# A change to a kernel

A Trainium2 kernel in raw Bass. Each change is traced through the code before it is run; then its result is given, and at the end why.

## The inputs

From the reference program:

~~~python
D_MODEL = 1024
BATCH = 1
SEQ = 256
DEPTH = 1
DEC_BATCH = 8
DEC_SEQ = 4
PAST_LEN = 2048
PAGE_SIZE = 128
POOL_WINDOWS = (2, 4, 8, 16)
POOL_GROUPS = 4
POOL_GROUP_DIM = D_MODEL // 8
D_POOL = POOL_GROUPS * POOL_GROUP_DIM
POOL_BUF = 16 - 1
RET_HEADS = 4
RET_DK = D_MODEL // 8
RET_DV = D_MODEL // 4
D_RET_K = RET_HEADS * RET_DK
D_RET_V = RET_HEADS * RET_DV
RET_CHUNK = 128
ROPE_BASE = 10000.0
IN_WIDTHS = (D_POOL, D_RET_K, D_RET_K, D_RET_V, D_RET_V, D_MODEL, D_MODEL)
D_IN = D_POOL + 2 * D_RET_K + 2 * D_RET_V + 2 * D_MODEL
N_EXPERTS = 64
TOP_K = 8
N_GROUPS = 8
TOPK_GROUPS = 4
D_EXPERT = D_MODEL // 4
ROUTED_SCALE = 2.5
N_MOD = 6
EPS = 1e-6
kernel_name = "hybrid_pool_retention_moe_decode_step"
_drawn_inputs = setup_inputs
def setup_inputs(seed: int = 0) -> dict:
    key = jax.random.key(seed)
    ks = jax.random.split(key, 32)
    nrm = jax.random.normal
    f32 = jnp.float32
    inp = {
        "x_prompt": nrm(ks[0], (BATCH, SEQ, D_MODEL), f32),
        "x_sample": nrm(ks[1], (DEC_BATCH, DEC_SEQ, D_MODEL), f32),
        "c_prompt": nrm(ks[2], (BATCH, D_MODEL), f32),
        "c_sample": nrm(ks[3], (DEC_BATCH, D_MODEL), f32),
        "state_pool": nrm(ks[4], (DEPTH, DEC_BATCH, POOL_BUF, D_POOL), f32),
        "state_ret": 0.5 * nrm(ks[5], (DEPTH, DEC_BATCH, RET_HEADS, RET_DK, RET_DV), f32),
        "w_ada": 0.5 * D_MODEL ** -0.5 * nrm(ks[6], (DEPTH, D_MODEL, N_MOD * D_MODEL), f32),
        "b_ada": 0.01 * nrm(ks[7], (DEPTH, N_MOD * D_MODEL), f32),
        "g_norm1": 1.0 + 0.01 * nrm(ks[8], (DEPTH, D_MODEL), f32),
        "w_in": D_MODEL ** -0.5 * nrm(ks[9], (DEPTH, D_MODEL, D_IN), f32),
        "w_pool_group": POOL_GROUP_DIM ** -0.5 * nrm(ks[10], (DEPTH, POOL_GROUPS, POOL_GROUP_DIM, POOL_GROUP_DIM), f32),
        "pool_scale": 1.0 + 0.1 * nrm(ks[11], (DEPTH, D_POOL), f32),
        "w_branch_pool": D_POOL ** -0.5 * nrm(ks[12], (DEPTH, D_POOL, D_MODEL), f32),
        "w_branch_ret": D_RET_V ** -0.5 * nrm(ks[13], (DEPTH, D_RET_V, D_MODEL), f32),
        "w_out": D_MODEL ** -0.5 * nrm(ks[14], (DEPTH, D_MODEL, D_MODEL), f32),
        "g_norm2": 1.0 + 0.01 * nrm(ks[15], (DEPTH, D_MODEL), f32),
        "w_router": D_MODEL ** -0.5 * nrm(ks[16], (DEPTH, D_MODEL, N_EXPERTS), f32),
        "b_router": 0.01 * nrm(ks[17], (DEPTH, N_EXPERTS), f32),
        "w_exp_gate": D_MODEL ** -0.5 * nrm(ks[18], (DEPTH, N_EXPERTS, D_MODEL, D_EXPERT), f32),
        "w_exp_up": D_MODEL ** -0.5 * nrm(ks[19], (DEPTH, N_EXPERTS, D_MODEL, D_EXPERT), f32),
        "w_exp_down": D_EXPERT ** -0.5 * nrm(ks[20], (DEPTH, N_EXPERTS, D_EXPERT, D_MODEL), f32),
        "w_sh_gate": D_MODEL ** -0.5 * nrm(ks[21], (DEPTH, D_MODEL, D_EXPERT), f32),
        "w_sh_up": D_MODEL ** -0.5 * nrm(ks[22], (DEPTH, D_MODEL, D_EXPERT), f32),
        "w_sh_down": D_EXPERT ** -0.5 * nrm(ks[23], (DEPTH, D_EXPERT, D_MODEL), f32),
        "g_final": 1.0 + 0.01 * nrm(ks[24], (D_MODEL,), f32),
    }
    return inp
def setup_inputs(seed=0):
    import zlib
    import numpy as np
    out = dict(_drawn_inputs(seed))
    spreads = {}
    factors = {}
    for name, (base, spread) in spreads.items():
        noise = np.random.default_rng([zlib.crc32(name.encode()), seed]).standard_normal(out[name].shape)
        drawn = base * np.exp(spread * noise) if base else spread * noise
        out[name] = __import__('jax').numpy.asarray(drawn.astype(out[name].dtype))
    for name, factor in factors.items():
        out[name] = (out[name] * factor).astype(out[name].dtype)
    return out
~~~

## The kernel

This version passes the check below. Parts that the changes do not touch are left out, as marked.

~~~python
from contextlib import ExitStack
import numpy as np
import concourse.bass as bass
from concourse import mybir
ALU = mybir.AluOpType
ACT = mybir.ActivationFunctionType
F32 = mybir.dt.float32
F32R = mybir.dt.float32r
I32 = mybir.dt.int32
AX_X = mybir.AxisListType.X
P = 128
D = 1024
KD = D // P
SEQ, DEC_B, DEC_L = 256, 8, 4
NS = DEC_B * DEC_L
T = SEQ + NS
TOK = [(0, P), (P, P), (SEQ, NS)]
PAST = 2048
WINDOWS = (2, 4, 8, 16)
PB = 15
G = 4
DV = 256
CHUNK = 128
NMOD = 6
NSEQ = 1 + DEC_B
E = 64
NG, EG = 8, 8
DE = 256
SCALE_OUT = 2.5
EPS = 1e-6
BC = 512
RING = 3
LOW = -1e30
C_ID, C_SWAP, C_ONES = 0, P, 2 * P
C_COS = 3 * P
C_SIN = C_COS + T
C_INTRA = C_SIN + T
C_QDEC = C_INTRA + G * P
C_INTRAS = C_QDEC + G * (CHUNK + NS)
C_ICNT = C_INTRAS + G * NS
C_KDEC = C_ICNT + G * 16
C_KDECS = C_KDEC + G
C_ROWB = C_KDECS + G
C_UP = C_ROWB + DEC_B
C_SLOT = C_UP + P
C_ENUM = C_SLOT + 64
C_OVER = C_ENUM + 1
C_FULL = C_OVER + 40
C_QUAD = C_FULL + 4
C_TWO = C_QUAD + 9
NC_COLS = C_TWO + 64
C = 64
KEY0 = 1000.0
MAX_OVER = 36
NCH = E + 40
MIN_Q, MAX_Q = E // 4, (E + MAX_OVER) // 4
Z_U, Z_Q, Z_K, Z_G, Z_A, Z_B = 0, 4, 8, 12, 20, 28
NZ = 36
V_ADA, V_G1, V_G2, V_GF, V_PS = 0, 48, 56, 64, 72
NV = 76
def log_decays():
    f = np.float32
    return np.log(f(1.0) - np.power(f(2.0), f(-5.0) - np.arange(G, dtype=f))).astype(f)
def shape_constants():
# ... lines 65 to 70 left out
    pos = np.concatenate([np.arange(SEQ), np.tile(PAST + np.arange(DEC_L), DEC_B)]).astype(f)
# ... lines 72 to 96 left out
    c[:, C_TWO:C_TWO + C] = np.tile(np.eye(C), (2, 1))
    return c.astype(np.float32)
def bcast(ap, at, n):
    wide = ap.unsqueeze(at)
    shape = list(wide.shape)
    shape[at] = n
    return wide.broadcast_to(shape)
def build(nc, consts, x_prompt, x_sample, c_prompt, c_sample, state_pool, state_ret, w_ada, b_ada, g_norm1,
# ... lines 105 to 110 left out
    with ExitStack() as ctx:
        def sb(name, shape):
            return ctx.enter_context(nc.sbuf_tensor(name, shape, F32))
        def sb_r(name, shape):
            return ctx.enter_context(nc.sbuf_tensor(name, shape, F32R))
        def sem(name):
            return ctx.enter_context(nc.semaphore(name))
# ... lines 118 to 130 left out
        def mb(name, shape):
            return mixer.enter_context(nc.sbuf_tensor(name, shape, F32))
        ring = mb("ring", [P, RING, KD * BC])
        S = mb("S", [P, G, DEC_B, DV])
# ... lines 135 to 144 left out
        PC = 4 * 2 * DE
        w_hi = [sb_r(f"w_hi{j}", [P, PC]) for j in range(4)]
        w_lo = [sb_r(f"w_lo{j}", [P, PC]) for j in range(4)]
        raw0 = sb("raw0", [P, PC])
        yh = sb_r("yh", [P, D])
        yl = sb_r("yl", [P, D])
        raw123 = sb("raw123", [P, 3, PC])
        raw = [raw0[:, :]] + [raw123[:, j, :] for j in range(3)]
        xsel = sb_r("xsel", [P, KD, 4, 2 * C])
        hr = sb_r("hr", [P, 2, 2, 4 * C])
# ... lines 155 to 171 left out
        ids = ctx.enter_context(nc.sbuf_tensor("ids", [1, NCH], I32))
        nquads = ctx.enter_context(nc.sbuf_tensor("nquads", [1, 1], I32))
        routing = ExitStack()
        rwork = routing.enter_context(nc.sbuf_tensor("rwork", [P, 1800], F32))
# ... lines 176 to 188 left out
        LP, LS = SEQ + PB, DEC_L + PB
        PW = G * LP + G * DEC_B * LS
# ... lines 191 to 198 left out
        bank = [ctx.enter_context(nc.psum_tensor(f"bank{i}", [P, 512], F32)) for i in range(8)]
        ready = [sem(f"ready{i}") for i in range(8)]
        free = [sem(f"free{i}") for i in range(8)]
        class Tiles:
            def __init__(self):
                self.n = 0
            def take(self, k=1):
                a = self.n
                self.n += k
                return a if k == 1 else range(a, a + k)
        def bk(ringno, n):
            return ringno * 4 + n % 4
        def fill_wait(pe, r, n, more=0):
            if isinstance(more, int) and n + 4 * more < 4:
                return
            pe.wait_ge(free[bk(r, n)], n // 4 + more)
        def read_wait(eng, r, n, more=0):
            eng.wait_ge(ready[bk(r, n)], n // 4 + 1 + more)
        def drain_wait(eng, r, n, more=0):
            eng.wait_ge(free[bk(r, n)], n // 4 + 1 + more)
        Z, Y = Tiles(), Tiles()
# ... lines 220 to 250 left out
        Z_END, Y_END = Z.n, Y.n
        mready = [sem(f"mready{i}") for i in range(8)]
        mfree = [sem(f"mfree{i}") for i in range(8)]
        M = Tiles()
# ... lines 255 to 267 left out
        M_TURN = 32
# ... lines 269 to 284 left out
        def m_fill_wait(pe, n, more=0):
            if n >= 8:
                pe.wait_ge(mfree[n % 8], n // 8 + more)
        def m_read_wait(eng, n, more=0):
            eng.wait_ge(mready[n % 8], n // 8 + 1 + more)
        def m_drain_wait(eng, n, more=0):
            eng.wait_ge(mfree[n % 8], n // 8 + 1 + more)
        ld = {k: sem(f"loaded_{k}") for k in ("consts", "x", "small", "pool", "state", "wpg", "router")}
        ring_in = [sem(f"ring_in{i}") for i in range(RING)]
        stored = sem("stored")
        S_ = {}
        for name in ("eps", "arow_t", "xT_sq", "h1", "rot", "qd_s", "pm", "kbl", "osq", "sig_ab", "silu_g",
                     "gated", "merged", "x1_sq", "h2", "router_set", "x2_sq", "yT", "gates_s", "yh_s", "sg_s", "xh_s", "xs_hi", "hh_s", "hl_s", "w_used", "y_staged",
                     "hi_done", "lo_done", "lo_pool",
                     "sel_s", "no_s", "chunks_s", "tables_s", "oh_s", "ohg_s", "zero_s"):
            S_[name] = sem(name)
        dve_chain = sem("dve_chain")
        N_ADA_A, N_UQK, N_V, N_FM, N_ADA_B = 4, 3, 2, 6, 8
# ... lines 303 to 318 left out
        def slot(n):
            return n % RING
        def wblk(n):
            return ring[:, slot(n), :].rearrange("p (k c) -> p k c", k=KD)
        def arrived(pe, n, more=0):
            pe.wait_ge(ring_in[slot(n)], 16 * (n // RING + 1) + more)
        def cols(w, c0):
            return w.rearrange("(k p) c -> p k c", p=P)[:, :, bass.ds(c0, BC)]
        win, wada = w_in[0], w_ada[0]
        raw_in = [sem(f"raw_in{j}") for j in range(4)]
        shared_in = [sem(f"shared_in{j}") for j in range(3)]
        loads = [16 if i % 6 >= 4 else 32 for i in range(12)]
        PER_TURN = sum(loads[i] for i in range(0, 12, 4))
        def piece_loaded(eng, i, q):
            v = (i // 12) * PER_TURN + sum(loads[j] for j in range(i % 4, i % 12 + 1, 4))
            eng.wait_ge(raw_in[i % 4], q * PER_TURN + v)
        def gate_up_rows(ap):
            return ap.rearrange("p (k f) -> p k f", k=4)
        def by_chunk(ap):
            return ap.rearrange("p f (j s) -> p f j s", j=2)
        def down_rows(ap):
            return ap.rearrange("p (f d) -> p f d", f=2)
        rat = [0]
        def part(n):
            rat[0] += n
            return rwork[:, rat[0] - n:rat[0]]
        def by_token(n):
            return part(3 * n).rearrange("p (t e) -> p t e", t=3)
# ... lines 347 to 357 left out
        N_FRONT_STORES = 1 + 2 + 1 + G
        block = ctx.enter_context(nc.Block())
        def load_turns(eng):
            eng.wait_ge(S_["chunks_s"], 1)
            return eng.value_load(nquads[0:1, 0:1], min_val=MIN_Q, max_val=MAX_Q)
        @block.sync
        def _(sp):
# ... lines 365 to 372 left out
            def used(n):
                read_wait(sp, *last_fill[n])
            def stream(n, src):
                if n >= RING:
                    used(n - RING)
                sp.dma_start(wblk(n), src).then_inc(ring_in[slot(n)], 16)
            def load_gate_up(dst, wg, wu, half, arrive):
                for m, w in enumerate((wg, wu)):
                    sp.dma_start(gate_up_rows(dst)[:, :, m * DE:(m + 1) * DE], w[:, 4 * half:4 * half + 4, :])\
                      .then_inc(arrive, 16)
            def routed(e):
                return (w_exp_gate[0, bass.ds(e, 1)].rearrange("a (k p) f -> p (a k) f", p=P),
                        w_exp_up[0, bass.ds(e, 1)].rearrange("a (k p) f -> p (a k) f", p=P),
                        w_exp_down[0, bass.ds(e, 1)].rearrange("a (f p) d -> p (a f) d", p=P))
            for j in range(N_ADA_A):
                stream(j, cols(wada, BC * j))
            sp.dma_start(prow, state_pool[0].rearrange("b r c -> (b r) c")).then_inc(ld["pool"], 16)
            for j in range(N_UQK + N_V):
                stream(n_uqk + j, cols(win, BC * j))
# ... lines 392 to 401 left out
            used(n_bp - RING)
            sp.dma_start(ring[:, slot(n_bp), :].rearrange("p (k c) -> p k c", k=G),
                         w_branch_pool[0].rearrange("(k p) c -> p k c", p=P)).then_inc(ring_in[slot(n_bp)], 16)
            for n in z_tail:
                drain_wait(sp, 0, n)
            sp.dma_start(new_pool_prompt[0, 0], ptail[0:PB, 0, :]).then_inc(stored, 16)
            sp.dma_start(new_pool_sample[0, :, PB - DEC_L:PB, :],
                         ptail[0:NS, 1, :]).then_inc(stored, 16)
            for j in range(2):
                stream(n_br + j, cols(w_branch_ret[0], BC * j))
            read_wait(sp, 0, z_o[-1][1])
            read_wait(sp, 1, y_ss[-1][3])
            for h in range(2):
                load_gate_up(raw[1 + h], w_sh_gate[0].rearrange("(k p) f -> p k f", p=P),
                             w_sh_up[0].rearrange("(k p) f -> p k f", p=P), h, shared_in[h])
            sp.dma_start(down_rows(raw[3]), w_sh_down[0].rearrange("(f p) d -> p f d", p=P)).then_inc(shared_in[2], 16)
            for j in range(2):
                stream(n_wo + j, cols(w_out[0], BC * j))
            drain_wait(sp, 1, y_s1[G - 1])
            sp.dma_start(new_ret_prompt[0, 0].rearrange("h d e -> d h e"), SP0[:, :, :]).then_inc(stored, 16)
            for h in range(G):
                for n in y_ss[h]:
                    drain_wait(sp, 1, n)
                sp.dma_start(new_ret_sample[0, :, h].rearrange("b d e -> d b e"), S[:, h, :, :]).then_inc(stored, 16)
            sp.wait_ge(stored, 16 * N_FRONT_STORES)
            for i in range(4):
                if i == 1:
                    m_read_wait(sp, m_sgu[3])
                if i == 3:
                    m_read_wait(sp, m_sd[-1])
                load_gate_up(raw[i], *routed(i // 2)[0:2], i % 2, raw_in[i])
            turns = load_turns(sp)
            with sp.Fori(0, turns) as q:
                experts = [routed(sp.value_load(ids[0:1, bass.ds(q * 4 + c, 1)], min_val=0, max_val=E - 1))
                           for c in range(6)]
                for s in range(2):
                    for j in range(2):
                        i = 6 * s + 4 + j
                        sp.wait_ge(S_["lo_done"], q * 8 + (4 * s + j + 1))
                        sp.dma_start(down_rows(raw[i % 4]), experts[2 * s + j][2]).then_inc(raw_in[i % 4], 16)
                    for j in range(2):
                        for h in range(2):
                            i = 6 * s + 6 + 2 * j + h
                            if j == 0:
                                sp.wait_ge(S_["lo_done"], q * 8 + (4 * s + 2 + h + 1))
                            else:
                                sp.wait_ge(S_["lo_pool"], q * 4 + (2 * s + h + 1))
                            load_gate_up(raw[i % 4], *experts[2 * s + 2 + j][0:2], h, raw_in[i % 4])
            sp.wait_ge(S_["y_staged"], 6)
            sp.dma_start(y_prompt[0].rearrange("(t p) d -> p t d", p=P), ystage[:, 0:2, :]).then_inc(stored, 16)
            sp.dma_start(y_sample.rearrange("b l d -> (b l) d"), ystage[0:NS, 2, :]).then_inc(stored, 16)
            sp.wait_ge(stored, 16 * (N_FRONT_STORES + 2))
        @block.tensor
        def _(pe):
            def done(ins, r, n):
                ins.then_inc(ready[bk(r, n)], 1)
            def out(r, n):
                return bank[bk(r, n)]
            def sums(r, n, rows, arrive=None):
                fill_wait(pe, r, n)
                for k, row in enumerate(rows):
                    if arrive is not None:
                        pe.wait_ge(arrive, k + 1)
                    last = pe.matmul(out(r, n)[:, 0:T], ones, row, start=(k == 0), stop=(k == len(rows) - 1))
                done(last, r, n)
            def ada(n0, z, y):
                fill_wait(pe, 1, y)
                def turn(j):
                    drain_wait(pe, 0, z[j])
                    for f in range(4):
                        c = (4 * j + f) * NSEQ
                        last = pe.transpose(out(1, y)[:, c:c + NSEQ], arow[:, j % 2, f * P:(f + 1) * P],
                                            ident[0:NSEQ, 0:NSEQ])
                    return last
                for j in range(len(z)):
                    arrived(pe, n0 + j)
                    fill_wait(pe, 0, z[j])
                    for k in range(KD):
                        last = pe.matmul(out(0, z[j])[0:NSEQ, :], cT[:, k, :], wblk(n0 + j)[:, k, :],
                                         start=(k == 0), stop=(k == KD - 1))
                    done(last, 0, z[j])
                    if j > 0:
                        turn(j - 1).then_inc(S_["arow_t"], 1)
                done(turn(len(z) - 1), 1, y)
            def feature_major(z0, w, srcT, kt=KD, nf=4, more=0, arrive=None):
                for f in range(nf):
                    fill_wait(pe, 0, z0 + f, more)
                    for k in range(kt):
                        if arrive is not None and f == 0:
                            pe.wait_ge(arrive, k + 1)
                        last = pe.matmul(out(0, z0 + f)[:, 0:T], w[:, k, f * P:(f + 1) * P], srcT[:, k, :],
                                         start=(k == 0), stop=(k == kt - 1))
                    done(last, 0, z0 + f)
# ... lines 495 to 512 left out
            for j in range(N_UQK):
                arrived(pe, n_uqk + j)
                feature_major(z_uqk[4 * j], wblk(n_uqk + j), hT, arrive=S_["h1"] if j == 0 else None)
            for j in range(8):
                fill_wait(pe, 0, z_swap[j])
                drain_wait(pe, 0, z_uqk[4 + j])
                done(pe.matmul(out(0, z_swap[j])[:, 0:T], swap, zT[:, Z_Q + j, :], start=True, stop=True), 0, z_swap[j])
            for j in range(N_V):
                arrived(pe, n_v + j)
                for t, (t0, w) in enumerate(TOK):
# ... lines 523 to 527 left out
                    done(last, 0, n)
            pe.wait_ge(ld["pool"], 16)
            fill_wait(pe, 0, z_pool)
            for g in range(G):
# ... lines 532 to 560 left out
            def scores(h):
                n = y_sc[h]
                fill_wait(pe, 1, n)
                for t, (t0, w) in enumerate(TOK):
                    last = pe.matmul(out(1, n)[0:w, t0:t0 + w], zT[:, Z_K + h, t0:t0 + w], zT[:, Z_Q + h, t0:t0 + w],
                                     start=True, stop=True)
                done(last, 1, n)
            def state_step(n, h, c):
                fill_wait(pe, 1, n)
                done(pe.matmul(out(1, n)[:, 0:DV], ktok[:, c, h * P:(h + 1) * P], v[:, c, h * DV:(h + 1) * DV],
                               start=True, stop=True), 1, n)
            def head_sums(h):
                pe.wait_ge(S_["osq"], h + 1)
                sums(1, y_hn[h], [hT[:, 4 + 2 * (h % 2) + et, :] for et in range(2)])
# ... lines 575 to 631 left out
            def filled(ins, n):
                ins.then_inc(mready[n % 8], 1)
            def mout(n):
                return bank[n % 8]
# ... lines 636 to 646 left out
            for i, (m, f) in enumerate([(0, 0), (0, 1), (1, 0), (1, 1)]):
                m_fill_wait(pe, m_sgu[i])
                for k in range(KD):
                    c0 = m * DE + f * P
                    last = pe.matmul(mout(m_sgu[i])[:, 0:T], gate_up_rows(raw[1 + k // 4])[:, k % 4, c0:c0 + P],
                                     hT[:, k, :], start=(k == 0), stop=(k == KD - 1))
                filled(last, m_sgu[i])
# ... lines 654 to 656 left out
            for t, (t0, w) in enumerate(TOK):
                for b in range(t + 1):
                    last = pe.matmul(mout(m_rank)[0:w, t * E:(t + 1) * E], (up if b == t else ones)[0:TOK[b][1], 0:w],
                                     sel[0:TOK[b][1], b, :], start=(b == 0), stop=(b == t))
            filled(last, m_rank)
# ... lines 662 to 677 left out
            for k in range(KD):
                m_fill_wait(pe, m_sd[k])
                for f in range(2):
                    last = pe.matmul(mout(m_sd[k])[:, 0:T], down_rows(raw[3])[:, f, k * P:(k + 1) * P], hidS[:, f, :],
                                     start=(f == 0), stop=(f == 1))
                filled(last, m_sd[k])
# ... lines 684 to 690 left out
            for n, rows in ((m_keyc, keyT), (m_gatec, gateT)):
                m_fill_wait(pe, n)
                for t, (t0, w) in enumerate(TOK):
                    w = 2 * NS if t == 2 and n == m_keyc else w
                    o = mout(n)[0:w, t * NCH:(t + 1) * NCH]
                    last = pe.matmul(o, rows[:, t0:t0 + w], selc[:, :], start=True, stop=(n != m_keyc))
                    if n == m_keyc:
                        last = pe.matmul(o, ones[0:E, 0:w], selb[:, :], start=False, stop=True)
                filled(last, n)
            def gather(n, c, more=0):
                m_fill_wait(pe, n, more)
                for k in range(2):
                    f0 = (2 * c + k) * P
                    o = mout(n)[:, k * 4 * C:(k + 1) * 4 * C]
                    for t in range(2):
                        pe.matmul(o, xh[:, t, f0:f0 + P], oh[:, t, :], start=(t == 0), stop=False)
                        pe.matmul(o, xl[:, t, f0:f0 + P], oh[:, t, :], start=False, stop=False)
                    last = pe.matmul(o, xs[:, f0:f0 + P], oh[0:2 * NS, 2, :], start=False, stop=True)
                filled(last, n)
            def scatter(n0, buf, more=0):
                for k in range(KD):
                    m_fill_wait(pe, n0 + k, more)
                    pe.matmul(mout(n0 + k)[:, 0:T], yh[:, k * P:(k + 1) * P], pt[buf][:, :], start=True, stop=False)
                    filled(pe.matmul(mout(n0 + k)[:, 0:T], yl[:, k * P:(k + 1) * P], pt[buf][:, :],
                                     start=False, stop=True), n0 + k)
            turns = load_turns(pe)
            for n in m_hx:
                m_drain_wait(pe, n)
            pe.wait_ge(S_["oh_s"], 1)
            for c in range(4):
                gather(m_a0[c], c)
            for n in m_a0:
                m_drain_wait(pe, n)
            pe.wait_ge(S_["zero_s"], 1)
            with pe.Fori(0, turns) as q:
                for s in range(2):
                    more = q * 4
                    if s == 0:
                        for n in m_a:
                            m_drain_wait(pe, n - M_TURN, more)
                    for j in range(2):
                        n = m_gu[s][j]
                        m_fill_wait(pe, n, more)
                        for h in range(2):
                            i = 6 * s + 2 * j + h
                            pe.wait_ge(S_["lo_done"], q * 8 + (4 * s + 2 * j + h + 1))
                            for k in range(4):
                                x = xsel[:, 4 * h + k, 2 * s + j, :]
                                pe.matmul(mout(n)[:, :], x, gate_up_rows(w_hi[i % 4][:, :])[:, k, :],
                                          start=(h == 0 and k == 0), stop=False)
                                last = pe.matmul(mout(n)[:, :], x, gate_up_rows(w_lo[i % 4][:, :])[:, k, :],
                                                 start=False, stop=(h == 1 and k == 3))
                            if h == 0:
                                last.then_inc(S_["w_used"], 1)
                        filled(last, n)
                    def halves(j):
                        m_drain_wait(pe, m_gu[s][j], more)
                        for mf in range(4):
                            c0 = mf * 2 * C + j * C
                            last = pe.matmul(mout(m_b[s])[:, c0:c0 + C], gu[j][:, mf * P:(mf + 1) * P],
                                             cst[:, C_TWO:C_TWO + C], start=True, stop=True)
                        return last
                    m_fill_wait(pe, m_b[s], more)
                    halves(0)
                    m_fill_wait(pe, m_t[s], more)
                    pe.wait_ge(S_["ohg_s"], q * 2 + (s + 1))
                    for t, (t0, w) in enumerate(TOK):
                        last = pe.transpose(mout(m_t[s])[:, t0:t0 + w], ohg[0:w, t, :], ident[0:w, 0:w])
                    filled(last, m_t[s])
                    if s == 1:
                        pe.wait_ge(S_["oh_s"], q + 2)
                        gather(m_a[0], 0, more)
                    filled(halves(1), m_b[s])
                    if s == 1:
                        gather(m_a[1], 1, more)
                        gather(m_a[2], 2, more)
                        gather(m_a[3], 3, more)
                    for n in m_c_before[s]:
                        m_drain_wait(pe, n, more)
                    scatter(m_e[s][0], 1 - s, more)
                    pe.wait_ge(S_["hl_s"], q * 2 + (s + 1))
                    for j in range(2):
                        i = 6 * s + 4 + j
                        pe.wait_ge(S_["lo_pool"], q * 4 + (2 * s + j + 1))
                        for c in range(2):
                            n = m_c[s][c]
                            if j == 0:
                                m_fill_wait(pe, n, more)
                            for f in range(2):
                                wh = down_rows(w_hi[i % 4][:, :])[:, f, c * BC:(c + 1) * BC]
                                wl = down_rows(w_lo[i % 4][:, :])[:, f, c * BC:(c + 1) * BC]
                                high, rest = (hr[:, f, u, j * C:j * C + 2 * C] for u in range(2))
                                pe.matmul(mout(n)[:, :], high, wh, start=(j == 0 and f == 0), stop=False)
                                pe.matmul(mout(n)[:, :], high, wl, start=False, stop=False)
                                last = pe.matmul(mout(n)[:, :], rest, wh, start=False, stop=(j == 1 and f == 1))
                            if j == 1:
                                filled(last, n)
                        if j == 0:
                            last.then_inc(S_["w_used"], 1)
            more = turns * 4
            for n in m_c_before[0]:
                m_drain_wait(pe, n, more)
            scatter(m_el[0], 1, more)
            m_fill_wait(pe, m_nf, more)
            for k in range(KD):
                pe.wait_ge(S_["x2_sq"], k + 1)
                last = pe.matmul(mout(m_nf)[:, 0:T], ones, sq2[:, k, :], start=(k == 0), stop=(k == KD - 1))
            filled(last, m_nf)
            pe.wait_ge(S_["yT"], 1)
            for t, (t0, w) in enumerate(TOK):
                for c in range(2):
                    n = m_y[2 * t + c]
                    m_fill_wait(pe, n, more)
                    for k in range(4):
                        last = pe.transpose(mout(n)[0:w, k * P:(k + 1) * P], hT[:, 4 * c + k, t0:t0 + w], ident)
                    filled(last, n)
        @block.gpsimd
        def _(pool):
            turns = load_turns(pool)
            with pool.Fori(0, turns) as q:
                for s in range(2):
                    for j in range(2):
                        i = 6 * s + 4 + j
                        pool.wait_ge(S_["hi_done"], q * 12 + (i + 1))
                        pool.tensor_tensor(w_lo[i % 4][:, :], raw[i % 4], w_hi[i % 4][:, :].bitcast(F32), ALU.subtract)\
                            .then_inc(S_["lo_pool"], 1)
        @block.scalar
        def _(act):
            def copy(dst, src, **kw):
                return act.activation(dst, src, ACT.Copy, **kw)
            def src(r, n):
                return bank[bk(r, n)]
            def freed(ins, r, n):
                ins.then_inc(free[bk(r, n)], 1)
            def root(r, n, mean_of, dst):
                read_wait(act, r, n)
                act.wait_ge(S_["eps"], 1)
                freed(act.activation(dst, src(r, n)[:, 0:T], ACT.Sqrt, scale=1.0 / mean_of, bias=eps_col[:, 0:1]), r, n)
            def ada_rows(z, turned):
                for j, n in enumerate(z):
                    read_wait(act, 0, n)
                    if j >= 2:
                        act.wait_ge(S_["arow_t"], turned + j - 1)
                    freed(copy(arow[:, j % 2, :], src(0, n)[0:NSEQ, :]), 0, n)
            for k in range(KD):
                read_wait(act, 0, z_x[k])
                freed(copy(xT[:, k, :], src(0, z_x[k])[:, 0:T]), 0, z_x[k])
            root(0, z_n1, D, rstd[:, :])
            ada_rows(z_ara, 0)
            for j in range(12):
                read_wait(act, 0, z_uqk[j])
                if j == 0:
                    act.wait_ge(S_["h1"], KD)
                freed(copy(zT[:, Z_U + j, :], src(0, z_uqk[j])[:, 0:T]), 0, z_uqk[j])
            for j in range(N_V):
                for t, (t0, w) in enumerate(TOK):
                    n = z_v[3 * j + t]
                    read_wait(act, 0, n)
                    freed(copy(v[0:w, t, j * BC:(j + 1) * BC], src(0, n)[0:w, :]), 0, n)
            read_wait(act, 0, z_pool)
            freed(copy(stT[:, :, :].rearrange("p g r -> p (g r)"), src(0, z_pool)[:, 0:480]), 0, z_pool)
            for t, w in enumerate([PB, NS]):
                read_wait(act, 0, z_tail[t])
                freed(copy(ptail[0:w, t, :], src(0, z_tail[t])[0:w, :]), 0, z_tail[t])
# ... lines 855 to 884 left out
            def msrc(n):
                return bank[n % 8]
            def mfreed(ins, n):
                ins.then_inc(mfree[n % 8], 1)
# ... lines 889 to 895 left out
            for t, (t0, w) in enumerate(TOK):
                for c in range(2):
                    n = m_hx[2 * t + c]
                    m_read_wait(act, n)
                    dst = xh[:, t, c * BC:(c + 1) * BC] if t < 2 else xs[0:NS, c * BC:(c + 1) * BC]
                    copy(dst, msrc(n)[0:w, :]).then_inc(S_["yh_s"], 1)
            for k in range(KD):
                m_read_wait(act, m_sd[k])
                mfreed(copy(acc[:, k, :], msrc(m_sd[k])[:, 0:T]), m_sd[k])
            def split_high(i, q=None):
                if q is None:
                    act.wait_ge(raw_in[i], loads[i])
                else:
                    piece_loaded(act, i, q)
                copy(w_hi[i % 4][:, :], raw[i % 4]).then_inc(S_["hi_done"], 1)
            def slots_high(n, c, more=0):
                m_read_wait(act, n, more)
                copy(xsel[:, 2 * c:2 * c + 2, :, 0:C],
                     msrc(n)[:, :].rearrange("p (k j s) -> p k j s", k=2, j=4)).then_inc(S_["xs_hi"], 1)
# ... lines 915 to 917 left out
            for i in range(1, 4):
                split_high(i)
            turns = load_turns(act)
            act.wait_ge(S_["zero_s"], 1)
            with act.Fori(0, turns) as q:
                for s in range(2):
                    more = q * 4
                    def gate_up_out(j):
                        n = m_gu[s][j]
                        m_read_wait(act, n, more)
                        mfreed(copy(gu[j][:, :], msrc(n)[:, :]), n)
# ... lines 929 to 941 left out
                    if s == 1:
                        for c in (1, 2, 3):
                            slots_high(m_a[c], c, more)
                    else:
                        split_high(6 * s + 6, q)
                    split_high(6 * s + 7, q)
# ... lines 948 to 951 left out
                    for c in range(2):
                        n = m_c[s][c]
                        m_read_wait(act, n, more)
                        act.activation(yh[:, c * BC:(c + 1) * BC], msrc(n)[:, :], ACT.Copy, scale=gslot[s][:, 0:1])\
                           .then_inc(S_["yh_s"], 1)
            more = turns * 4
            m_read_wait(act, m_nf, more)
            mfreed(act.activation(rstd[:, :], msrc(m_nf)[:, 0:T], ACT.Sqrt, scale=1.0 / D, bias=eps_col[:, 0:1]), m_nf)
# ... lines 960 to 965 left out
        def _(dve):
            chain = [0]
            def link(ins):
                chain[0] += 1
                ins.then_inc(dve_chain, 1)
                dve.wait_ge(dve_chain, chain[0])
            def src(r, n):
                return bank[bk(r, n)]
            def freed(ins, r, n):
                ins.then_inc(free[bk(r, n)], 1)
            def toks(ap):
                return ap.rearrange("p k (b l) -> p k b l", b=DEC_B)
            def normed(sums_at):
                drain_wait(dve, *sums_at)
                link(dve.reciprocal(rstd[:, :], rstd[:, :]))
                link(dve.tensor_tensor(hT[:, :, :], xT[:, :, :], bcast(rstd[:, :], 1, KD), ALU.mult))
            def modulation_scale(g_at, scale):
                link(dve.scalar_tensor_tensor(gs[:, :, :], modT[:, scale:scale + KD, :], 1.0,
                                              bcast(vecT[:, g_at:g_at + KD], 2, NSEQ), ALU.add, ALU.mult))
            def modulate(shift, modulated):
                hs = toks(hT[:, :, SEQ:T])
                link(dve.tensor_tensor(hs, hs, bcast(gs[:, :, 1:NSEQ], 3, DEC_L), ALU.mult))
                dve.tensor_tensor(hs, hs, bcast(modT[:, shift:shift + KD, 1:NSEQ], 3, DEC_L), ALU.add)
                for k in range(KD):
                    dve.tensor_scalar(hT[:, k, 0:SEQ], hT[:, k, 0:SEQ], gs[:, k, 0:1], modT[:, shift + k, 0:1],
                                      ALU.mult, ALU.add).then_inc(modulated, 1)
            def mod_rows(y, j0, count):
                read_wait(dve, 1, y)
                freed(dve.tensor_tensor(modT[:, j0:j0 + count, :],
                                        src(1, y)[:, 0:count * NSEQ].rearrange("p (j s) -> p j s", s=NSEQ),
                                        bcast(vecT[:, V_ADA + j0:V_ADA + j0 + count], 2, NSEQ), ALU.add), 1, y)
# ... lines 997 to 1048 left out
            for g in range(G):
                sp_, ss_ = views[g % 2]
                u = zT[:, Z_U + g, :]
                link(dve.tensor_tensor(sp_[:, g, PB:PB + 16], sp_[:, g, PB:PB + 16],
                                       cst[:, C_ICNT + 16 * g:C_ICNT + 16 * (g + 1)], ALU.mult))
                dve.tensor_tensor(u[:, 0:16], sp_[:, g, PB:PB + 16], u[:, 0:16], ALU.subtract)
                dve.scalar_tensor_tensor(u[:, 16:SEQ], sp_[:, g, PB + 16:LP], 1.0 / WINDOWS[g], u[:, 16:SEQ],
                                         ALU.mult, ALU.subtract)
                us = u[:, SEQ:T].rearrange("p (b l) -> p b l", b=DEC_B)
                dve.scalar_tensor_tensor(us, ss_[:, g, :, PB:LS], 1.0 / WINDOWS[g], us, ALU.mult, ALU.subtract)\
                   .then_inc(S_["pm"], 1)
            dve.wait_ge(S_["pm"], G)
            for t, (t0, w) in enumerate(TOK):
                read_wait(dve, 0, z_kt[t])
                dst, dec = (ktok[:, t, :], C_KDEC) if t < 2 else (ktoks, C_KDECS)
                last = dve.tensor_tensor(dst.rearrange("p (h d) -> p h d", h=G),
                                         src(0, z_kt[t])[0:w, :].rearrange("p (h d) -> p h d", h=G),
# ... lines 1066 to 1073 left out
            def masked(h):
                n = y_sc[h]
                read_wait(dve, 1, n)
                dve.tensor_tensor(sT[:, h % 2, 0:SEQ].rearrange("p (c q) -> p c q", c=2),
                                  src(1, n)[:, 0:SEQ].rearrange("p (c q) -> p c q", c=2),
                                  bcast(cst[:, C_INTRA + h * P:C_INTRA + (h + 1) * P], 1, 2), ALU.mult)
                freed(dve.tensor_tensor(sT[0:NS, h % 2, SEQ:T], src(1, n)[0:NS, SEQ:T],
                                        cst[0:NS, C_INTRAS + h * NS:C_INTRAS + (h + 1) * NS], ALU.mult), 1, n)
                read_wait(dve, 1, y_s0[h])
                freed(dve.tensor_copy(SP0[:, h, :], src(1, y_s0[h])[:, 0:DV]), 1, y_s0[h])
            def under_gate(h):
                dve.wait_ge(S_["silu_g"], 1)
                drain_wait(dve, 1, y_hn[h])
                u = zT[:, Z_U + h, :]
                link(dve.reciprocal(u, u))
                gg = zT[:, Z_G + 2 * h:Z_G + 2 * h + 2, :]
                link(dve.tensor_tensor(gg, gg, bcast(u, 1, 2), ALU.mult))
                for et in range(2):
                    o = zT[:, (Z_Q, Z_K)[et] + h, :]
                    g_ = zT[:, Z_G + 2 * h + et, :]
                    last = dve.tensor_tensor(g_, g_, o, ALU.mult)
                last.then_inc(S_["gated"], 1)
# ... lines 1096 to 1126 left out
            def residual(z, k, gate, last_sem):
                read_wait(dve, 0, z)
                m = src(0, z)
                tmp = zT[:, 8 + k, SEQ:T]
                dve.scalar_tensor_tensor(xT[:, k, 0:SEQ], m[:, 0:SEQ], modT[:, gate + k, 0:1], xT[:, k, 0:SEQ],
                                         ALU.mult, ALU.add)
                freed(dve.tensor_tensor(tmp.rearrange("p (b l) -> p b l", b=DEC_B),
                                        m[:, SEQ:T].rearrange("p (b l) -> p b l", b=DEC_B),
                                        bcast(modT[:, gate + k, 1:NSEQ], 2, DEC_L), ALU.mult), 0, z)
                drain_wait(dve, 0, z)
                link(dve.tensor_tensor(xT[:, k, SEQ:T], xT[:, k, SEQ:T], tmp, ALU.add))
                dve.tensor_tensor(zT[:, k, :], xT[:, k, :], xT[:, k, :], ALU.mult).then_inc(last_sem, 1)
# ... lines 1139 to 1163 left out
            link(dve.tensor_scalar(gmask, grep[:, :, 0:NG], 1.5 * LOW, None, ALU.is_le))
            link(dve.tensor_scalar(gfill, gmask, 1.0, -LOW, ALU.subtract, ALU.mult))
            by_group = lambda ap: ap.rearrange("p t (g e) -> p (t g) e", g=NG)
            one = lambda ap: bcast(ap.rearrange("p t g -> p (t g)"), 2, EG)
# ... lines 1168 to 1182 left out
            def msrc(n):
                return bank[n % 8]
            def mfreed(ins, n):
                ins.then_inc(mfree[n % 8], 1)
# ... lines 1187 to 1197 left out
            for t, (t0, w) in enumerate(TOK):
                for c in range(2):
# ... lines 1200 to 1202 left out
                    cc = slice(c * BC, (c + 1) * BC)
                    hi, lo = (xh[:, t, cc], xl[:, t, cc]) if t < 2 else (xs[0:NS, cc], xs[NS:2 * NS, cc])
                    mfreed(dve.tensor_tensor(lo, msrc(n)[0:w, :], hi.bitcast(F32), ALU.subtract), n)
            m_read_wait(dve, m_keyT)
            dve.tensor_copy(keyT[:, 0:T], msrc(m_keyT)[0:E, 0:T])
# ... lines 1208 to 1222 left out
            dve.wait_ge(S_["no_s"], 1)
            link(dve.tensor_scalar(later, cst[0:E, C_OVER:C_OVER + 40], e_ob, None, ALU.subtract))
            link(dve.tensor_scalar(right, later, e_no, None, ALU.is_lt))
            link(dve.scalar_tensor_tensor(over, later, 0.0, right, ALU.is_ge, ALU.mult))
# ... lines 1227 to 1239 left out
            for n, dst in ((m_keyc, keyc), (m_gatec, gatec)):
                m_read_wait(dve, n)
                dve.tensor_copy(dst[:, 0:2, :].rearrange("p t c -> p (t c)"), msrc(n)[:, 0:2 * NCH])
                w = 2 * NS if n == m_keyc else NS
                mfreed(dve.tensor_copy(dst[0:w, 2, :], msrc(n)[0:w, 2 * NCH:3 * NCH]), n)
            m_drain_wait(dve, m_keyc)
            m_drain_wait(dve, m_gatec)
            def slots(chunk, before):
                if before is not None:
                    dve.wait_ge(S_["ohg_s"], before)
                four = keyc[:, :, bass.ds(chunk, 4)]
                row = bcast(bcast(cst[:, C_SLOT:C_SLOT + C], 1, 4), 1, 3)
                dve.tensor_tensor(oh[:, :, :].rearrange("p t (j s) -> p t j s", j=4), row, bcast(four, 3, C),
                                  ALU.is_equal).then_inc(S_["oh_s"], 1)
            def gated_slots(chunk, pair, count):
                dve.wait_ge(S_["oh_s"], count)
                two = gatec[:, :, bass.ds(chunk, 2)]
                ones_ = oh[:, :, pair * 2 * C:(pair + 1) * 2 * C].bitcast(F32)
                dve.tensor_tensor(ohg[:, :, :].rearrange("p t (j s) -> p t j s", j=2),
                                  ones_.rearrange("p t (j s) -> p t j s", j=2), bcast(two, 3, C),
                                  ALU.mult).then_inc(S_["ohg_s"], 1)
            def split_low(i, hi_count):
                dve.wait_ge(S_["hi_done"], hi_count)
                dve.tensor_tensor(w_lo[i % 4][:, :], raw[i % 4], w_hi[i % 4][:, :].bitcast(F32), ALU.subtract)\
                   .then_inc(S_["lo_done"], 1)
            def slots_low(n, c, count):
                dve.wait_ge(S_["xs_hi"], count)
                x = xsel[:, 2 * c:2 * c + 2, :, :]
                mfreed(dve.tensor_tensor(x[:, :, :, C:2 * C], msrc(n)[:, :].rearrange("p (k j s) -> p k j s", k=2, j=4),
                                         x[:, :, :, 0:C].bitcast(F32), ALU.subtract), n)
            def add_up(n0, more=0):
                for k in range(KD):
                    m_read_wait(dve, n0 + k, more)
                    mfreed(dve.tensor_tensor(acc[:, k, :], acc[:, k, :], msrc(n0 + k)[:, 0:T], ALU.add), n0 + k)
            slots(0, None)
            gated_slots(0, 0, 1)
            for n in m_sd:
                m_drain_wait(dve, n)
            dve.memset(pt[1][:, :].bitcast(F32), 0.0)
            dve.memset(hr[:, :, :, :].bitcast(F32), 0.0)
            dve.memset(yh[:, :].bitcast(F32), 0.0)
            dve.memset(yl[:, :].bitcast(F32), 0.0).then_inc(S_["zero_s"], 1)
            split_low(0, 1)
            for c in range(4):
                slots_low(m_a0[c], c, c + 1)
            for i in range(1, 4):
                split_low(i, i + 1)
            turns = load_turns(dve)
            with dve.Fori(0, turns) as q:
                for s in range(2):
                    more = q * 4
                    if s == 1:
                        m_read_wait(dve, m_a[3] - M_TURN, more)
                        slots(q * 4 + 4, q * 2 + 2)
                    def multiply():
                        dve.wait_ge(S_["sg_s"], q * 2 + (s + 1))
                        mfreed(dve.tensor_tensor(hid.rearrange("p f s -> p (f s)"), sg.rearrange("p f s -> p (f s)"),
                                                 msrc(m_b[s])[:, 4 * C:8 * C], ALU.mult), m_b[s])
                    def hidden_low():
                        dve.wait_ge(S_["hh_s"], q * 2 + (s + 1))
                        dve.tensor_tensor(by_chunk(hr[:, :, 1, :])[:, :, :, 0:C], by_chunk(hid),
                                          by_chunk(hr[:, :, 0, :])[:, :, :, 0:C].bitcast(F32), ALU.subtract)\
                           .then_inc(S_["hl_s"], 1)
                    def by_slots():
                        m_read_wait(dve, m_t[s], more)
                        dve.tensor_reduce(gslot[s][:, :], msrc(m_t[s])[:, 0:T], AX_X, ALU.add)
                        mfreed(dve.tensor_scalar(pt[s][:, :], msrc(m_t[s])[:, 0:T], 0.0, None, ALU.is_gt), m_t[s])
                        gated_slots(q * 4 + (2 * s + 2), 1 - s, q + (s + 1))
                    if s == 0:
                        multiply()
                        hidden_low()
                        by_slots()
                    else:
                        by_slots()
                        slots_low(m_a[0], 0, q * 4 + 5)
                        multiply()
                        hidden_low()
                        for c in (1, 2, 3):
                            slots_low(m_a[c], c, q * 4 + (5 + c))
                    add_up(m_e[s][0], more)
                    for i in range(6, 10):
                        split_low(6 * s + i, q * 12 + (6 * s + i + 1))
                    for c in range(2):
                        n = m_c[s][c]
                        dve.wait_ge(S_["yh_s"], q * 4 + (6 + 2 * s + c + 1))
                        cc = slice(c * BC, (c + 1) * BC)
                        last = dve.scalar_tensor_tensor(yl[:, cc], msrc(n)[:, :], gslot[s][:, 0:1],
                                                        yh[:, cc].bitcast(F32), ALU.mult, ALU.subtract)
                        mfreed(last, n)
            more = turns * 4
            add_up(m_el[0], more)
            for k in range(KD):
                m_drain_wait(dve, m_el[k], more)
                dve.scalar_tensor_tensor(xT[:, k, 0:SEQ], acc[:, k, 0:SEQ], modT[:, 5 * KD + k, 0:1], xT[:, k, 0:SEQ],
                                         ALU.mult, ALU.add)
            fs = toks(acc[:, :, SEQ:T])
            link(dve.tensor_tensor(fs, fs, bcast(modT[:, 5 * KD:6 * KD, 1:NSEQ], 3, DEC_L), ALU.mult))
            link(dve.tensor_tensor(xT[:, :, SEQ:T], xT[:, :, SEQ:T], acc[:, :, SEQ:T], ALU.add))
            for k in range(KD):
                dve.tensor_tensor(sq2[:, k, :], xT[:, k, :], xT[:, k, :], ALU.mult).then_inc(S_["x2_sq"], 1)
            m_drain_wait(dve, m_nf, more)
            link(dve.reciprocal(rstd[:, :], rstd[:, :]))
            link(dve.tensor_tensor(hT[:, :, :], xT[:, :, :], bcast(rstd[:, :], 1, KD), ALU.mult))
            dve.tensor_tensor(hT[:, :, :], hT[:, :, :], bcast(vecT[:, V_GF:V_GF + KD], 2, T), ALU.mult)\
               .then_inc(S_["yT"], 1)
_INS = ["x_prompt", "x_sample", "c_prompt", "c_sample", "state_pool", "state_ret", "w_ada", "b_ada", "g_norm1",
        "w_in", "w_pool_group", "pool_scale", "w_branch_pool", "w_branch_ret", "w_out", "g_norm2", "w_router",
        "b_router", "w_exp_gate", "w_exp_up", "w_exp_down", "w_sh_gate", "w_sh_up", "w_sh_down", "g_final"]
_OUTS = [(1, SEQ, D), (DEC_B, DEC_L, D), (1, 1, PB, 512), (1, 1, G, P, DV), (1, DEC_B, PB, 512), (1, DEC_B, G, P, DV)]
def kernel(**inputs):
    import concourse.bacc as bacc
    from concourse.bass_utils import run_bass_kernel_spmd
    nc = bacc.Bacc("TRN2", target_bir_lowering=False, num_devices=1)
    arrays = {"consts": shape_constants()}
    args = [nc.dram_tensor("consts", arrays["consts"].shape, F32, kind="ExternalInput").ap()]
    for name in _INS:
        arrays[f"in_{name}"] = np.ascontiguousarray(inputs[name])
        args.append(nc.dram_tensor(f"in_{name}", arrays[f"in_{name}"].shape, F32, kind="ExternalInput").ap())
    for i, shape in enumerate(_OUTS):
        args.append(nc.dram_tensor(f"out_{i}", shape, F32, kind="ExternalOutput").ap())
    build(nc, *args)
    r = run_bass_kernel_spmd(nc, [arrays], core_ids=[0])
    return tuple(r.results[0][f"out_{i}"] for i in range(len(_OUTS)))
~~~

## The check

Each version is built for the chip and then run in the instruction-level simulator with its race detector on. The run must end, and the outputs must be finite and agree with the reference within bounds. A version can fail by a data race, a semaphore race, a deadlock, NaN or inf, wrong values, a read of memory that it has not written, or a refusal by the build. The simulator fills memory that was never written with NaN and refuses most reads of bytes that still belong to an earlier tile.

## Change 1, to the kernel above

~~~diff
--- before.py
+++ after.py
@@ -437,15 +437,15 @@
                 for s in range(2):
                     for j in range(2):
                         i = 6 * s + 4 + j
-                        sp.wait_ge(S_["lo_done"], q * 8 + (4 * s + j + 1))
+                        sp.wait_ge(S_["lo_pool"], q * 4 + (2 * s + j + 1))
                         sp.dma_start(down_rows(raw[i % 4]), experts[2 * s + j][2]).then_inc(raw_in[i % 4], 16)
                     for j in range(2):
                         for h in range(2):
                             i = 6 * s + 6 + 2 * j + h
                             if j == 0:
-                                sp.wait_ge(S_["lo_done"], q * 8 + (4 * s + 2 + h + 1))
+                                sp.wait_ge(S_["lo_done"], q * 8 + (4 * s + h + 1))
                             else:
-                                sp.wait_ge(S_["lo_pool"], q * 4 + (2 * s + h + 1))
+                                sp.wait_ge(S_["lo_done"], q * 8 + (4 * s + 3 + h))
                             load_gate_up(raw[i % 4], *experts[2 * s + 2 + j][0:2], h, raw_in[i % 4])
             sp.wait_ge(S_["y_staged"], 6)
             sp.dma_start(y_prompt[0].rearrange("(t p) d -> p t d", p=P), ystage[:, 0:2, :]).then_inc(stored, 16)
@@ -733,7 +733,10 @@
                         m_fill_wait(pe, n, more)
                         for h in range(2):
                             i = 6 * s + 2 * j + h
-                            pe.wait_ge(S_["lo_done"], q * 8 + (4 * s + 2 * j + h + 1))
+                            if j == 0:
+                                pe.wait_ge(S_["lo_pool"], q * 4 + (2 * s + h + 1))
+                            else:
+                                pe.wait_ge(S_["lo_done"], q * 8 + (4 * s + h + 1))
                             for k in range(4):
                                 x = xsel[:, 4 * h + k, 2 * s + j, :]
                                 pe.matmul(mout(n)[:, :], x, gate_up_rows(w_hi[i % 4][:, :])[:, k, :],
@@ -771,7 +774,7 @@
                     pe.wait_ge(S_["hl_s"], q * 2 + (s + 1))
                     for j in range(2):
                         i = 6 * s + 4 + j
-                        pe.wait_ge(S_["lo_pool"], q * 4 + (2 * s + j + 1))
+                        pe.wait_ge(S_["lo_done"], q * 8 + (4 * s + 3 + j))
                         for c in range(2):
                             n = m_c[s][c]
                             if j == 0:
@@ -806,14 +809,17 @@
                     filled(last, n)
         @block.gpsimd
         def _(pool):
+            def split_low(i, hi_count):
+                pool.wait_ge(S_["hi_done"], hi_count)
+                pool.tensor_tensor(w_lo[i % 4][:, :], raw[i % 4], w_hi[i % 4][:, :].bitcast(F32), ALU.subtract)\
+                    .then_inc(S_["lo_pool"], 1)
+            for i in range(2):
+                split_low(i, i + 1)
             turns = load_turns(pool)
             with pool.Fori(0, turns) as q:
                 for s in range(2):
-                    for j in range(2):
-                        i = 6 * s + 4 + j
-                        pool.wait_ge(S_["hi_done"], q * 12 + (i + 1))
-                        pool.tensor_tensor(w_lo[i % 4][:, :], raw[i % 4], w_hi[i % 4][:, :].bitcast(F32), ALU.subtract)\
-                            .then_inc(S_["lo_pool"], 1)
+                    for i in (6, 7):
+                        split_low(6 * s + i, q * 12 + (6 * s + i + 1))
         @block.scalar
         def _(act):
             def copy(dst, src, **kw):
@@ -1279,10 +1285,9 @@
             dve.memset(hr[:, :, :, :].bitcast(F32), 0.0)
             dve.memset(yh[:, :].bitcast(F32), 0.0)
             dve.memset(yl[:, :].bitcast(F32), 0.0).then_inc(S_["zero_s"], 1)
-            split_low(0, 1)
             for c in range(4):
                 slots_low(m_a0[c], c, c + 1)
-            for i in range(1, 4):
+            for i in range(2, 4):
                 split_low(i, i + 1)
             turns = load_turns(dve)
             with dve.Fori(0, turns) as q:
@@ -1291,6 +1296,8 @@
                     if s == 1:
                         m_read_wait(dve, m_a[3] - M_TURN, more)
                         slots(q * 4 + 4, q * 2 + 2)
+                    for i in (4, 5):
+                        split_low(6 * s + i, q * 12 + (6 * s + i + 1))
                     def multiply():
                         dve.wait_ge(S_["sg_s"], q * 2 + (s + 1))
                         mfreed(dve.tensor_tensor(hid.rearrange("p f s -> p (f s)"), sg.rearrange("p f s -> p (f s)"),
@@ -1304,20 +1311,23 @@
                         m_read_wait(dve, m_t[s], more)
                         dve.tensor_reduce(gslot[s][:, :], msrc(m_t[s])[:, 0:T], AX_X, ALU.add)
                         mfreed(dve.tensor_scalar(pt[s][:, :], msrc(m_t[s])[:, 0:T], 0.0, None, ALU.is_gt), m_t[s])
+                    def next_gated():
                         gated_slots(q * 4 + (2 * s + 2), 1 - s, q + (s + 1))
                     if s == 0:
                         multiply()
+                        by_slots()
                         hidden_low()
-                        by_slots()
+                        next_gated()
                     else:
                         by_slots()
+                        next_gated()
                         slots_low(m_a[0], 0, q * 4 + 5)
                         multiply()
                         hidden_low()
                         for c in (1, 2, 3):
                             slots_low(m_a[c], c, q * 4 + (5 + c))
                     add_up(m_e[s][0], more)
-                    for i in range(6, 10):
+                    for i in (8, 9):
                         split_low(6 * s + i, q * 12 + (6 * s + i + 1))
                     for c in range(2):
                         n = m_c[s][c]
@@ -1335,6 +1345,7 @@
             fs = toks(acc[:, :, SEQ:T])
             link(dve.tensor_tensor(fs, fs, bcast(modT[:, 5 * KD:6 * KD, 1:NSEQ], 3, DEC_L), ALU.mult))
             link(dve.tensor_tensor(xT[:, :, SEQ:T], xT[:, :, SEQ:T], acc[:, :, SEQ:T], ALU.add))
+            dve.wait_ge(S_["lo_pool"], turns * 4 + 2)
             for k in range(KD):
                 dve.tensor_tensor(sq2[:, k, :], xT[:, k, :], xT[:, k, :], ALU.mult).then_inc(S_["x2_sq"], 1)
             m_drain_wait(dve, m_nf, more)
~~~

### Trace

1. Hunks, in order.
 - SP: the waits before refilling `raw[i % 4]` are swapped between `lo_pool` and `lo_done`, with new counts.
 - PE gate/up: `j == 0` waits on `lo_pool`, `j == 1` on `lo_done`.
 - PE down: waits on `lo_done`.
 - Pool: subtracts pieces 0 and 1 before its loop, then pieces 6s+6 and 6s+7 in it (`w_lo`, `raw`, `w_hi`).
 - DVE prologue: only pieces 2 and 3.
 - DVE loop: pieces 6s+4 and 6s+5 at the head, 6s+8 and 6s+9 late.
 - DVE: `gated_slots` leaves `by_slots` and becomes `next_gated`; at s=0 `by_slots` precedes `hidden_low`.
 - DVE tail: a wait for `lo_pool` at `turns * 4 + 2` before `sq2`.

2. Producer counts. Pool increments `lo_pool` for pieces 0, 1 (values 1, 2), then in turn q for 6, 7 (4q+3, 4q+4) and 12, 13 (4q+5, 4q+6). Pieces 12 and 13 of turn q are 0 and 1 of turn q+1, at 4(q+1)+1 and +2. DVE increments `lo_done` for 2, 3 (1, 2), then 4, 5 (8q+3, 8q+4), 8, 9 (8q+5, 8q+6), 10, 11 (8q+7, 8q+8), 14, 15 (8q+9, 8q+10). Each semaphore still has one incrementing engine.

3. Does SP wait for the piece that last held the slot?
 - Down piece 6s+4+j replaces 6s+j. `q * 4 + (2 * s + j + 1)` gives 1, 2 at q=0, s=0 and 3, 4 at s=1: pieces 0, 1, 6, 7.
 - Piece 6s+6+h replaces 6s+2+h. `q * 8 + (4 * s + h + 1)` gives 1, 2 and 5, 6: pieces 2, 3, 8, 9.
 - Piece 6s+8+h replaces 6s+4+h. `4 * s + 3 + h` gives 3, 4 and 7, 8: pieces 4, 5, 10, 11.
 - At q=1 the first `lo_pool` wait is 5, which is piece 12 of turn 0, now piece 0. At q=turns-1 the largest wait is 8q+8, below the final 8q+10.
 All counts match.

4. PE waits. Gate/up j=0 reads pieces 6s+h: 4q+2s+h+1, from Pool. j=1 reads 6s+2+h: 8q+4s+h+1, from DVE. Down reads 6s+4+j: 8q+4s+3+j, so 3, 4, 7, 8. These agree with step 2, so PE never reads a `w_lo` slot before its subtraction has completed.

5. Can Pool overwrite a `w_lo` slot that PE still reads? Pool's piece 6 goes to slot 2, earlier piece 2, written by DVE and read by PE. Pool waits `hi_done` at 12q+7, and ACT raises that after overwriting `w_hi[2]`. That ACT write itself needs PE to be done with slot 2. The signals are `w_used` and the fills of `m_gu` and `m_c`; ACT's own waits lie in the lines left out. The high and low matmuls of a piece are issued together, and the PE page says MATMULs complete in program order, so the signal on the low matmul covers both. The diff does not alter ACT, so the rule that `hi_done` of piece i follows PE's use of piece i-4 carries over to either subtracting engine. The old and new writer of a slot are thus ordered through PE and ACT.

6. Can ACT overwrite `w_hi` while Pool still subtracts from it? ACT's next piece in the slot waits for `raw_in`, whose DMA follows SP's wait of step 3 on that very subtraction. Closed by `piece_loaded(act, i, q)`.

7. Pool's early writes to `w_lo[0]` and `w_lo[1]`. The mixer memory seems to be reused there: ring is 48 KiB, `w_hi` takes 32 KiB, so these two buffers fall on ring slot 2 if the bases agree. Formerly DVE wrote them after its memsets; now only `hi_done` gates Pool. Piece 0's high part follows ACT's `m_sd` copies (its `split_high(0)` is in the left-out lines just before `for i in range(1, 4)`). The `m_sd` matmuls come after every `w_out` matmul in PE order, and their moving operand `hidS` comes from the later normalisation. Ring reads are therefore behind the wait. `raw[0]` is loaded only after `sp.wait_ge(stored, 16 * N_FRONT_STORES)`, which also covers the stores from `S`. The memsets name `pt`, `hr`, `yh`, `yl`, not `w_lo`.

8. Does the DVE head wait make a cycle? At s=0 DVE needs `hi_done` 12q+5 and 12q+6 before `multiply`.
 - The raw loads need `lo_pool` 4q+1 and 4q+2, already produced by Pool in the prologue or previous turn.
 - Slot release needs gate/up of pieces 0 and 1, which needs `m_gu` empty, `xsel` ready and `lo_pool`; all lie before this point.
 - At s=1, `slots(q * 4 + 4, q * 2 + 2)` is issued before the splits, so PE's `oh_s` wait at q+2 can be met. Pieces 6, 7 come from Pool; 8, 9 from DVE's own earlier half.

 The doubtful part is ACT's order: if `split_high(6s+4)` or `(6s+5)` came after its copy into `hr`, which needs `multiply`, there would be a cycle. Those lines are left out. `gate_up_out` opens the half and pieces 6 and 7 close the printed part, so both splits fall in the hidden stretch together with the silu and `hr` copies; no printed line shows a cycle.

9. The late splits 8, 9 wait for `hi_done` 12q+9, +10. Their raw loads need `lo_done` 8q+3, +4, given at the head. Slots 0 and 1 are released by the down matmuls, which need `hl_s` and `lo_done` 3, 4; `hidden_low` is already issued. `scatter` fills `m_e`, and `add_up` drains it before these splits. Pool's 6 and 7 wait on ACT alone. No loop closes here.

10. Reordered `by_slots` at s=0. PE fills `m_t[0]` before `filled(halves(1), m_b[s])`, so once `multiply` has run `m_t` is ready. `gslot[0]` was last read by ACT in the previous turn, ahead of DVE's `yh_s` wait; `pt[0]` was last read by the scatter drained in `add_up`. `next_gated` overwrites `ohg` after `m_read_wait(dve, m_t[s], more)`, so the transposes are done. `hidden_low` still waits `hh_s` after `multiply`; `hid` is ordered by ACT's copy following the `mfree` of `m_b`. The `ohg_s` count remains one per half.

11. Tail. Pool's total is 2 + 4·turns, exactly the added wait, so it can be met and it sits before `sq2` and, through `yT`, before any `ystage` write. Pool's final reads of `raw` and writes of `w_lo` thus precede any reuse by those. The writes to `xT` and `acc` before it touch neither buffer. Pool operands are all SBUF with no PSUM, at [128, 2048], as in the removed instruction. On DVE both SBUF inputs start at partition 0, so the different-quadrant hang condition on the Vector page does not arise.

12. Weighing. Every changed count matches the producer sequence, and both engines' slot hand-overs remain chained. The riskiest new access is Pool's prologue write of `w_lo[0]`, closed by `pool.wait_ge(S_["hi_done"], hi_count)`. The remaining doubt is ACT's unseen order against the DVE head wait, which would show as a hang. The forecast is that the version passes.

Verdict before the run: it passes the check (chance of passing: 83 in 100).

### Result

The version passed the check.

## Why change 1 passed

A near version failed with a data race:

~~~text
RaceCondition: Single-core race (core 0)
WRITE(raw123) without proper synchronization with prior op READ(raw123) which is Pool instruction #79, but this WRITE is only synchronized with Pool instructions through #77.
Prior Instruction I-2082 :  PL TensorTensor wait:S[hi_done]>=R[Pool_tmp_2079] out=[dt.float32r@w_lo1_set:[[2048, 128], [1, 2048]]] in=[dt.float32@raw123_set:[[6144, 128], [1, 2048]], dt.float32@w_hi1_set:[[2048, 128], [1, 2048]]] op=AluOpType.subtract  update:S[lo_pool]++1
[cut]
~~~

From that version to this one:

~~~diff
--- before.py
+++ after.py
@@ -1346,4 +1346,5 @@
             link(dve.tensor_tensor(fs, fs, bcast(modT[:, 5 * KD:6 * KD, 1:NSEQ], 3, DEC_L), ALU.mult))
             link(dve.tensor_tensor(xT[:, :, SEQ:T], xT[:, :, SEQ:T], acc[:, :, SEQ:T], ALU.add))
+            dve.wait_ge(S_["lo_pool"], turns * 4 + 2)
             for k in range(KD):
                 dve.tensor_tensor(sq2[:, k, :], xT[:, k, :], xT[:, k, :], ALU.mult).then_inc(S_["x2_sq"], 1)
~~~

The weakest place is the end of the last turn. Pool now subtracts `for i in (6, 7)` in both halves, so each turn ends with pieces 12 and 13 in slots 0 and 1. After the last turn no gate/up consumes them. Within turn q, SP and the matmuls wait for `lo_pool` only up to 4q+4, so 4·turns+1 and 4·turns+2 have no waiter.

In the message, Pool instruction #79 subtracts into `w_lo1` and reads `raw123`: piece 13 fits, as 13 % 4 = 1. A later WRITE to `raw123` is ordered only through #77. The writer is cut off; likely it is ACT's copy into `ystage`, `ystage` being storage reused from `raw123` (its definition is left out), which follows the added line through `yT` and PE's `m_y` transposes.

The only differing line, `dve.wait_ge(S_["lo_pool"], turns * 4 + 2)`, closes it: Pool gives 2 increments before the loop and 4 per turn, so the wait needs all of them. In the original kernel DVE itself did pieces 12 to 15, ahead of its own `yT` increment, which covers them and which PE waits for before the `m_y` transposes, and PE waited for Pool's last two, pieces 10 and 11, before the down matmuls.

The rule is the message's: a write must be synchronized with an earlier read on another engine. The overview page agrees that engines meet only through semaphores. A chip was not run.

The trace in hindsight. Step 11 decided it: total 2 + 4·turns, equal to the wait. It did not say why nothing else waits for pieces 12 and 13.

Step 5, "the signal on the low matmul covers both": in the down loop the signal is on the `rest, wh` matmul; program order still covers both.

Step 8, "pieces 6 and 7 close the printed part": at s=1 the printed lines split only piece 13, and `yh` writes follow.

Step 10, "`gslot[0]` was last read by ACT": DVE's own `yl` instruction reads it afterwards.

Steps 5, 7, 8 and 10 leaned on left-out ACT lines; step 7 guessed that the ring overlaps `w_lo`. The pass settles step 8's hang and shows no race at step 7's write in the simulator.

To carry over. When prefetch work moves to another engine, count its increments through the last turn, where the usual consumer never comes, and check that a later writer of the bytes it reads waits for the final count.
